# A change to a kernel

A Trainium2 kernel in raw Bass. Each change is traced through the code before it is run; then its result is given, and at the end why.

## The inputs

From the reference program:

~~~python
D_MODEL = 1024
BATCH = 1
SEQ = 512
DEPTH = 1
DEC_BATCH = 8
DEC_SEQ = 4
PAST_LEN = 4096
PAGE_SIZE = 128
D_MIX = D_MODEL
D_CONV = D_MIX // 2
CONV_GROUPS = 8
CONV_W = 3
D_MLSTM = D_MIX - D_CONV
MLSTM_HEADS = 4
MLSTM_DH = D_MLSTM // MLSTM_HEADS
MLSTM_CHUNK = 64
D_IN = 3 * D_CONV + 4 * D_MLSTM + 2 * MLSTM_HEADS
PEER_HEADS = 8
PEER_NKEYS = 128
PEER_NEXP = PEER_NKEYS * PEER_NKEYS
PEER_DKEY = 256
PEER_DHALF = PEER_DKEY // 2
PEER_TOPK = 16
PEER_BLOCK = 256
EPS = 1e-6
kernel_name = "hybrid_conv_mlstm_peer_adaln_step"
_drawn_inputs = setup_inputs
def setup_inputs(seed: int = 0) -> dict:
    key = jax.random.key(seed)
    ks = jax.random.split(key, 32)
    nrm = jax.random.normal
    f32 = jnp.float32
    D = D_MODEL
    return {
        "x_prompt": nrm(ks[0], (BATCH, SEQ, D), f32),
        "x_sample": nrm(ks[1], (DEC_BATCH, DEC_SEQ, D), f32),
        "c_prompt": nrm(ks[2], (BATCH, D), f32),
        "c_sample": nrm(ks[3], (DEC_BATCH, D), f32),
        "state_conv": 0.5 * nrm(ks[4], (DEPTH, DEC_BATCH, CONV_W - 1, D_CONV), f32),
        "state_mlstm_C": 0.1 * nrm(ks[5], (DEPTH, DEC_BATCH, MLSTM_HEADS, MLSTM_DH, MLSTM_DH), f32),
        "state_mlstm_n": 0.1 * nrm(ks[6], (DEPTH, DEC_BATCH, MLSTM_HEADS, MLSTM_DH), f32),
        "state_mlstm_m": 0.5 * nrm(ks[7], (DEPTH, DEC_BATCH, MLSTM_HEADS), f32),
        "w_mod": 0.5 * D ** -0.5 * nrm(ks[8], (DEPTH, D, 6 * D), f32),
        "b_mod": 0.02 * nrm(ks[9], (DEPTH, 6 * D), f32),
        "g_mix": 1.0 + 0.02 * nrm(ks[10], (DEPTH, D), f32),
        "w_in": D ** -0.5 * nrm(ks[11], (DEPTH, D, D_IN), f32),
        "w_conv": CONV_W ** -0.5 * nrm(ks[12], (DEPTH, CONV_W, D_CONV), f32),
        "b_i": 0.1 * nrm(ks[13], (DEPTH, MLSTM_HEADS), f32),
        "b_f": jnp.linspace(3.0, 6.0, MLSTM_HEADS, dtype=f32)[None, :] + 0.1 * nrm(ks[14], (DEPTH, MLSTM_HEADS), f32),
        "g_conv": 1.0 + 0.02 * nrm(ks[15], (DEPTH, D_CONV), f32),
        "g_mlstm": 1.0 + 0.02 * nrm(ks[16], (DEPTH, D_MLSTM), f32),
        "w_out": D_MIX ** -0.5 * nrm(ks[17], (DEPTH, D_MIX, D), f32),
        "g_ffn": 1.0 + 0.02 * nrm(ks[18], (DEPTH, D), f32),
        "w_pq": D ** -0.5 * nrm(ks[19], (DEPTH, D, PEER_HEADS * PEER_DKEY), f32),
        "sub_keys": PEER_DHALF ** -0.5 * nrm(ks[20], (DEPTH, 2, PEER_HEADS, PEER_NKEYS, PEER_DHALF), f32),
        "u_tab": D ** -0.5 * nrm(ks[21], (DEPTH, PEER_NEXP, D), f32),
        "v_tab": nrm(ks[22], (DEPTH, PEER_NEXP, D), f32),
        "g_final": 1.0 + 0.02 * nrm(ks[23], (D,), f32),
    }
def setup_inputs(seed=0):
    import zlib
    import numpy as np
    out = dict(_drawn_inputs(seed))
    spreads = {}
    factors = {'g_conv': 50.509, 'g_mlstm': 50.652, 'g_final': 25.113, 'g_ffn': 14.475}
    for name, (base, spread) in spreads.items():
        noise = np.random.default_rng([zlib.crc32(name.encode()), seed]).standard_normal(out[name].shape)
        drawn = base * np.exp(spread * noise) if base else spread * noise
        out[name] = __import__('jax').numpy.asarray(drawn.astype(out[name].dtype))
    for name, factor in factors.items():
        out[name] = (out[name] * factor).astype(out[name].dtype)
    return out
~~~

## The kernel

This version passes the check below. Parts that the changes do not touch are left out, as marked.

~~~python
from contextlib import ExitStack
import concourse.bass as bass
from concourse import mybir
F32 = mybir.dt.float32
F32R = mybir.dt.float32r
BF16 = mybir.dt.bfloat16
U32 = mybir.dt.uint32
ALU = mybir.AluOpType
ACT = mybir.ActivationFunctionType
AXX = mybir.AxisListType.X
P = 128
D = 1024
KT = D // P
TP = 512
NB, NL = 8, 4
TS = NB * NL
T = TP + TS
HF = T // 2
NH = 4
DH = 128
DC = 512
CT = DC // P
NSEQ = 1 + NB
# ... lines 24 to 27 left out
NMA, NMS, NMOD = 8, 20, 24
PAIR_AFTER = {n: NMA + i for i, n in enumerate((1, 2, 3, 5, 6, 7, 9, 10, 11, 13, 14, 15))}
NQ, NC, NOUT, NPQ = 16, 12, KT, HP
U_CONV = 1 + NQ
U_OUT = U_CONV + NC
U_PQ = U_OUT + NOUT
# ... lines 34 to 36 left out
GR = 32 + NH
# ... lines 38 to 61 left out
UG = 6
PB = P * TS // P
NDOT = P + PB
# ... lines 65 to 111 left out
def build(nc, a, o):
    with ExitStack() as ctx:
# ... lines 114 to 138 left out
        bmask = keep("bmask", [TS, NB])
# ... lines 140 to 144 left out
        sq = keep("sq", [P, 2, T])
        rs = keep("rs", [P, T])
        fsel = keep("fsel", [P, CT + NH, GR])
        dsel = keep("dsel", [P, NH, GR])
# ... lines 149 to 151 left out
        WS_AT = RAW_AT + RAW * 4096
# ... lines 153 to 156 left out
        C_AT = Z_AT + 34816
        TAIL = C_AT + 17408 + 8224 + 768
# ... lines 159 to 170 left out
        xc = at("xc", [P, CT, T], C_AT)
        bg = at("bg", [P, CT, T], C_AT + 8704)
        up = at("up", [P, CT, 2 + TP], C_AT + 17408)
        us = at("us", [P, CT, NB, 2 + NL], C_AT + 17408 + 8224)
# ... lines 175 to 186 left out
        bselr = at("bselr", [GR, NH, P], TAIL + 6 * 2176 + 256 + 2048, F32R)
        cp = at("cp", [P, CT, 2], WS_AT + 16384)
        cs = at("cs", [P, CT, NB, 2], WS_AT + 16384 + 32)
        grp = at("grp", [GR, T], TAIL + 2176)
        erow = at("erow", [GR, T], TAIL + 2 * 2176)
        drow = at("drow", [GR, T], TAIL + 3 * 2176)
        grHi = at("grHi", [GR, T], C_AT + 17408 + 2 * 2176, F32R)
        grLo = at("grLo", [GR, T], C_AT + 17408 + 3 * 2176, F32R)
# ... lines 195 to 203 left out
        ktok = mix("ktok", [P, NH + 1, DH])
        vtok = mix("vtok", [P, NH + 1, DH])
        vw = mix("vw", [P, NH, DH + 1])
        er = mix("er", [P, EW + TS])
        vsw = mix("vsw", [TS, DH])
        vsm = mix("vsm", [TS, NB, DH])
        csb = mix("csb", [P, NB, DH])
        cst = mix("cst", [P, NH, DH])
        wsm = mix("wsm", [TS, NB])
        npo = mix("npo", [P, NH])
        n0 = mix("n0", [P, NH, NB])
        at_ = TAIL + 6 * 2176 + 256
        wib = at("wib", [P, NH, TS + NB], at_)
# ... lines 217 to 219 left out
        nso = at("nso", [P, NH, NB], at_ + 1824)
        bsel = at("bsel", [8, CT, P], MIX_AT)
# ... lines 222 to 287 left out
        y_b = peer("y_b", [P, D])
        assert zp[0] - 4 * D >= Z_AT + KT * T * 4
        yo = at("yo", [P, KT, T], Z_AT)
        ga_dram = nc.dram_tensor("gelu_scratch", (NCH, P, TD), F32, kind="Internal").ap()
        gt_dram = nc.dram_tensor("gate_scratch", (NCH // 4, P, NTB, 4 * TB), F32, kind="Internal").ap()
        ps = ctx.enter_context(nc.psum_tensor("ps", [P, 8, 512], F32))
        def pair(n):
# ... lines 295 to 301 stand in the diff
        g_cols = flat[:, 6 * 512:6 * 512 + TD]
        iota_p = flat[:, 6 * 512 + TD:7 * 512]
        y_rows = h_rows
        def late_bank(n):
            return (0, 1, 6, 7)[n % 4]
        def sem(name):
            return ctx.enter_context(nc.semaphore(name))
# ... lines 309 to 336 left out
        s_convout = sem("conv_state_copied")
# ... lines 338 to 355 left out
        s_drow = sem("denominator_rows_ready")
        s_dsq = sem("denominator_term_ready")
        s_gsum = sem("group_mean_squares_ready")
        s_grow = sem("group_rows_ready")
        s_ghi = sem("group_rows_hi_ready")
        s_glo = sem("group_rows_lo_ready")
        s_gacc = sem("group_sums_added")
# ... lines 363 to 368 stand in the diff
        s_gsq = sem("group_square_ready")
        s_gst = sem("group_sum_done")
        s_grms = sem("group_rms_ready")
        s_y = sem("mixer_normed")
        s_x1 = sem("residual_added")
        s_key = sem("keys_landed")
# ... lines 375 to 417 left out
            def link(ins):
                n[0] += 1
                ins.then_inc(s, 1)
                eng.wait_ge(s, n[0])
# ... lines 422 to 426 left out
        def smp(ap):
            return ap.rearrange("p k (b l) -> p k b l", l=NL)
        def over(ap, n):
            return ap.unsqueeze(len(ap.shape)).broadcast_to(list(ap.shape) + [n])
        block = ctx.enter_context(nc.Block())
        @block.sync
        def _(sp):
            sp.dma_start(cT[:], a["cT"]).then_inc(s_cond, 16)
            def load(p):
                if p >= RAW:
                    kind, i, u = STREAM[p - RAW]
                    if kind == "unit":
# ... lines 439 to 444 left out
            for p in range(AT_UNIT[1]):
                load(p)
                if p == 1:
                    sp.dma_start(vec[:], a["vecs"]).then_inc(s_vec, 16)
                    sp.dma_start(small[:, 0:10], a["rows"]).then_inc(s_vec, 16)
            sp.dma_start(us[:, :, :, 0:2], a["sconv"]).then_inc(s_state, 16)
            sp.dma_start(n0[:], a["n0"]).then_inc(s_n0, 16)
            sp.dma_start(csb[:], a["C0"][:, 0]).then_inc(s_c0, 16)
            p = AT_UNIT[1]
            for h in range(NH):
# ... lines 455 to 458 left out
                sp.wait_ge(s_stc, h + 1)
                sp.dma_start(o["C_s"][:, h], csb[:]).then_inc(s_out, 16)
                if h + 1 < NH:
                    sp.wait_ge(s_out, 16 * (h + 1))
                    sp.dma_start(csb[:], a["C0"][:, h + 1]).then_inc(s_c0, 16)
            sp.dma_start(o["C_p"], cst[:]).then_inc(s_out, 16)
            sp.dma_start(o["n_p"], npo[:]).then_inc(s_out, 16)
            sp.dma_start(o["n_s"], nso[:]).then_inc(s_out, 16)
            sp.dma_start(o["m"], mout).then_inc(s_out, 16)
            sp.wait_ge(s_convout, 1)
            sp.dma_start(o["conv_p"], cp[:]).then_inc(s_out, 16)
            sp.dma_start(o["conv_s"], cs[:]).then_inc(s_out, 16)
            for q in range(p, AT_UNIT[U_PQ]):
                load(q)
            sp.wait_ge(s_gbc, CT + NH)
            sp.dma_start(keys[:], a["keys"]).then_inc(s_key, 16)
            for q in range(AT_UNIT[U_PQ], len(STREAM)):
# ... lines 476 to 515 left out
        def _(pool):
# ... lines 517 to 525 left out
            link(pool.affine_select(out=bsel[:], in_=bsel[:], compare_op=ALU.is_ge, fill=0.0, base=0,
                                    pattern=[[P, CT], [1, P]], channel_multiplier=-64))
            pool.affine_select(out=bsel[:], in_=bsel[:], compare_op=ALU.is_ge, fill=0.0, base=63,
                               pattern=[[-P, CT], [-1, P]], channel_multiplier=64)
# ... lines 530 to 538 left out
            link(pool.affine_select(out=bmask[:], in_=bmask[:], compare_op=ALU.is_ge, fill=0.0, base=0,
                                    pattern=[[-NL, NB]], channel_multiplier=1))
            pool.affine_select(out=bmask[:], in_=bmask[:], compare_op=ALU.is_ge, fill=0.0, base=NL - 1,
                               pattern=[[NL, NB]], channel_multiplier=-1)
            link(pool.affine_select(out=smask[:], in_=smask[:], compare_op=ALU.is_ge, fill=0.0, base=0,
                                    pattern=[[-NL, NB], [0, NL]], channel_multiplier=1))
            pool.affine_select(out=smask[:], in_=smask[:], compare_op=ALU.is_ge, fill=0.0, base=0,
                               pattern=[[1, TS]], channel_multiplier=-1).then_inc(s_const, 1)
            for p, (kind, i, u) in enumerate(STREAM):
                if kind == "unit":
                    pool.wait_ge(s_whi, i + 1)
                    pool.tensor_tensor(wLo[:, i % 2], raw[:, p % RAW], wHi[:, i % 2].bitcast(F32),
                                       ALU.subtract).then_inc(s_wlo, 1)
                elif NMA <= i < NMS:
# ... lines 553 to 555 left out
                    pool.tensor_tensor(mLo[:, u], raw[:, p % RAW], mHi[:, i % 2, u].bitcast(F32),
                                       ALU.subtract).then_inc(s_mlo, 1)
            def lo_part(n):
                pool.wait_ge(s_thi, n + 1)
                pool.tensor_tensor(tLo[:, n % SPL], tab[:, n % TABS], tHi[:, n % SPL].bitcast(F32), ALU.subtract).then_inc(s_tlo, 1)
# ... lines 561 to 571 left out
                for q in gathers(n):
                    gather(q)
        @block.tensor
        def _(pe):
            mm = nc.tensor.matmul
            def square_sum(r):
                pe.wait_ge(s_ssq, KT * (r + 1))
# ... lines 579 to 589 stand in the diff
                    for w, x, first, end in ((lo, hHi, k == 0, False), (hi, hHi, False, False),
                                             (hi, hLo, False, k == KT - 1)):
                        for h in range(2):
                            last = mm(pair(n)[:, h], w, x[:, k, h * HF:(h + 1) * HF], start=first, stop=end)
                last.then_inc(s_pj, 1)
            def mod_bank(m):
                if m < NMA:
                    return m % 2
                return 4 + m % 2 if m < NMS else 6
            def mod_rows(m):
# ... lines 600 to 607 left out
                for k in range(KT):
                    last = mm(ps[0:NSEQ, mod_bank(m), 0:2 * P], cT[:, k, :], raw[:, p:p + 2, k, :], start=(k == 0), stop=(k == KT - 1))
                last.then_inc(s_modp, 1)
            def mod_rows_split(m):
                pe.wait_ge(s_mlo, 2 * (m - NMA + 1))
                pe.wait_ge(s_modr, m - 1)
                for k in range(KT):
                    for w in (mLo, mHi[:, m % 2]):
                        last = mm(ps[0:2 * NSEQ, mod_bank(m), 0:2 * P], c2[:, k, :], w[:, :, k, :],
                                  start=(k == 0 and w is mLo), stop=(k == KT - 1 and w is not mLo))
                last.then_inc(s_modp, 1)
            def mod_columns(m):
                bank, c = (6 if m < NMA // 2 else m // 2, 18 * (m % 4 if m < NMA // 2 else m % 2)) if m < NMA else (7, 18 * (m - (NMA if m < NMS else NMS)))
                pe.wait_ge(s_modr, m + 1)
                for u in range(2):
                    if NMA <= m < NMS:
                        last = mm(ps[:, bank, c + NSEQ * u:c + NSEQ * (u + 1)], mrow2[:, m % 2, u * P:(u + 1) * P], ident2[:],
                                  start=True, stop=True)
                    else:
                        last = mm(ps[:, bank, c + NSEQ * u:c + NSEQ * (u + 1)], mrow[:, m % 2, u * P:(u + 1) * P],
# ... lines 628 to 639 left out
            unit(0, 0, 0)
            pe.wait_ge(s_c2, 1)
            for n in range(1, U_CONV):
                unit(n, max(n - 1, 0))
                m = PAIR_AFTER.get(n - 1)
                if m is not None:
                    mod_columns(m)
                m = PAIR_AFTER.get(n)
                if m is not None:
                    mod_rows_split(m)
                if n == 13:
                    pe.wait_ge(s_rows, 1)
                    pe.wait_ge(s_rowx, 1)
                    for h in range(NH):
                        mm(ps[:, 6, 40 * h:40 * h + TS + NB], sel[:, h, :], small[:, 10:50], start=True, stop=True)
                    for w, src in enumerate((row_r, row_li)):
                        for i in range(NH + 1):
                            m = P if i < NH else TS
                            c = 160 + (w * (NH + 1) + i) * NH
                            last = nc.tensor.transpose(ps[0:m, 6, c:c + NH], src[0:NH, i * P:i * P + m], ident[0:NH, 0:NH])
                    last.then_inc(s_col, 1)
            def conv_unit(n):
# ... lines 662 to 673 stand in the diff
                    pe.wait_ge(s_colc, 1)
                else:
                    pe.wait_ge(s_stc, h)
                for i in range(NH):
                    nc.tensor.transpose(ps[:, 3, i * P:(i + 1) * P], zk[:, h, i * P:(i + 1) * P], ident[:])
                    nc.tensor.transpose(ps[:, 4, i * P:(i + 1) * P], zv[:, h, i * P:(i + 1) * P], ident[:])
                nc.tensor.transpose(ps[0:TS, 2, 0:P], zk[:, h, TP:T], ident[:])
                nc.tensor.transpose(ps[0:TS, 2, P:2 * P], zv[:, h, TP:T], ident[:]).then_inc(s_tok, 1)
                mm(ps[:, 6, :], sel[:, h, :], row_m[:, 0:TP], start=True, stop=True)
                mm(ps[:, 5, 320:320 + TS], sel[:, h, :], row_m[:, TP:T], start=True, stop=True).then_inc(s_bc, 1)
# ... lines 684 to 686 left out
                for i, (b, c) in enumerate(((3, 0), (4, 0), (5, 0), (4, 384))):
                    mm(ps[:, b, c:c + TP - i * P], zk[:, h, i * P:(i + 1) * P], zq[:, h, i * P:TP], start=True, stop=True)
                mm(ps[0:TS, 5, 256:256 + TS], zk[:, h, TP:T], zq[:, h, TP:T], start=True, stop=True).then_inc(s_sp, 1)
# ... lines 690 to 695 left out
                for i in range(NH):
                    mm(ps[:, 6, i * P:TP], vtok[:, i, :], er[:, EOFF[i]:EOFF[i] + TP - i * P],
# ... lines 698 to 700 left out
                for b in range(NB):
                    mm(ps[:, 2, 256 + b * NL:256 + (b + 1) * NL], csb[:, b, :], qwi[:, h, b * NL:(b + 1) * NL],
                       start=(b == 0), stop=False)
                mm(ps[:, 2, 256:256 + TS], vtok[0:TS, NH, :], er[0:TS, EW:EW + TS], start=False, stop=True).then_inc(s_num, 1)
                if h == 0:
                    pe.wait_ge(s_mods, 1)
                for i in range(NH):
                    mm(ps[0:GR, 7, i * P:TP], dsel[:, h, :], er[:, EOFF[i]:EOFF[i] + TP - i * P],
                       start=(h == 0 and i == 0), stop=(h == NH - 1 and i == NH - 1))
# ... lines 710 to 739 stand in the diff
            mod_columns(NMS)
            mod_rows(NMS + 2)
            mod_columns(NMS + 1)
            mod_rows(NMS + 3)
            mod_columns(NMS + 2)
            mod_columns(NMS + 3)
            def query(j):
                n = U_PQ + j
                unit(n, n - 1, 2 * KT if j == 0 else None)
            def key_scores(j):
                pe.wait_ge(s_ev, U_PQ + j + 1)
# ... lines 751 to 755 left out
                for i, t0 in enumerate(STILES):
                    mm(ps[:, b, i * P:(i + 1) * P], qT[:, j % 2, t0:t0 + P], keys[:, j, :], start=True, stop=True)
                mm(ps[:, b + 1, 0:P], q_b[:, j % 2], keys[:, j, :], start=True, stop=True).then_inc(s_scp, 1)
# ... lines 759 to 765 left out
            def sparse_h(parts):
                for k in range(KT):
                    for i in range(2):
                        last = mm(h_rows[:, k * P:(k + 1) * P], parts[i][:, k], identR[:], start=(i == 0), stop=(i == 1))
                last.then_inc(s_hr, 1)
            def product(n, hi_in, lo_in, bank, ready=None):
                pe.wait_ge(s_tlo, n + 1)
                for k in range(KT):
                    hi, lo = tHi[:, n % SPL, k, :], tLo[:, n % SPL, k, :]
                    if ready is not None:
                        pe.wait_ge(s_alo, ready + k)
                    for w, x, first, end in ((lo, hi_in, k == 0, False), (hi, hi_in, False, False),
                                             (hi, lo_in, False, k == KT - 1)):
                        last = mm(ps[:, bank, 0:TD], w, x[:, k, 0:TD], start=first, stop=end)
                last.then_inc(s_prod, 1)
            def gate_product(st):
                pe.wait_ge(s_oh, st + 1)
                for part in range(2):
# ... lines 784 to 786 left out
                    for t in range(4):
                        last = mm(ps[:, GATE_BANKS[i % 3], t * P:(t + 1) * P], oh2[:, st % 2, 4 * part + t, :],
# ... lines 789 to 809 left out
            for n in range(NCH, NT):
# ... lines 811 to 818 left out
                if n == N_FOLD:
                    pe.wait_ge(s_yb, 1)
                    pe.wait_ge(s_flush, n - NCH - 1)
                    for k in range(KT):
                        last = mm(ps[:, late_bank(n + 2), k * TS:(k + 1) * TS], y_b[:, k * P:(k + 1) * P], fold[:],
# ... lines 824 to 832 left out
        def _(act):
            link = linker(act, s_ach)
            f = nc.scalar.activation
            def square(r, k):
# ... lines 837 to 840 left out
                f(sq[:, k % 2], xT[:, k], ACT.Square).then_inc(s_sq, 1)
            def rms(r):
                act.wait_ge(s_nrm, r + 1)
                f(rs[:].rearrange("p (h t) -> p h t", h=2), ps[:, 4:6, 0:HF], ACT.Sqrt, bias=eps[:], scale=1.0 / D).then_inc(s_rms, 1)
            def hi_part(n):
# ... lines 846 to 851 left out
                nc.scalar.copy(wHi[:, n % 2], raw[:, p % RAW]).then_inc(s_whi, 1)
            def h_hi_samples(r, k0, k1):
                act.wait_ge(s_smp, 3 if r else k0 // 4 + 1)
                nc.scalar.copy(hHi[:, k0:k1, TP:T], hf[:, k0:k1, TP:T]).then_inc(s_hhs, 1)
# ... lines 856 to 861 left out
            act.sem_inc(s_gelu, 2)
# ... lines 863 to 866 left out
            def mod_rows_out(m):
# ... lines 868 to 870 left out
                rows, n = (mrow2, 2 * NSEQ) if NMA <= m < NMS else (mrow, NSEQ)
                b = m % 2 if m < NMA else 4 + m % 2 if m < NMS else 6
                f(rows[:, m % 2], ps[0:n, b, 0:2 * P], ACT.Identity).then_inc(s_modr, 1)
            def mod_hi(m):
# ... lines 875 to 878 left out
                for u in range(2):
                    p = AT_MOD[m, u]
                    act.wait_ge(s_raw[p % RAW], 16 * (p // RAW + 1))
                    nc.scalar.copy(mHi[:, m % 2, u], raw[:, p % RAW]).then_inc(s_mhi, 1)
# ... lines 883 to 904 left out
            for n in range(1, U_CONV):
                kind, i = (n - 1) // 4, (n - 1) % 4
                evacuate(n, dest[kind][:, i], ACT.Sigmoid if kind == 3 else ACT.Identity, DH ** -0.5 if kind == 1 else 1.0)
# ... lines 908 to 920 left out
                if n == 14:
                    act.wait_ge(s_col, 1)
                    f(wib[:].rearrange("p h c -> p (h c)"), ps[:, 6, 0:NH * (TS + NB)], ACT.Identity)
                    rows = ps[:, 6, 160:200].rearrange("p (w i h) -> p w i h", w=2, h=NH)
                    f(rcol[:, :, 0:NH, :], rows[:, :, 0:NH, :], ACT.Identity)
                    f(rcol[0:TS, :, NH, :], rows[0:TS, :, NH, :], ACT.Identity).then_inc(s_colc, 1)
            def conv_out(n):
                if n is None:
                    return
                i, kind = (n - U_CONV) // 3, (n - U_CONV) % 3
                if kind == 1:
                    act.wait_ge(s_pj, n + 1)
                    f(up[:, i, 2:2 + HF], ps[:, 0, 0:HF], ACT.Identity)
                    f(up[:, i, 2 + HF:2 + TP], ps[:, 1, 0:TP - HF], ACT.Identity)
                    f(us[:, i, :, 2:2 + NL], ps[:, 1, TP - HF:HF].rearrange("p (b l) -> p b l", l=NL),
                      ACT.Identity).then_inc(s_ev, 1)
                else:
                    evacuate(n, (xc if kind == 0 else bg)[:, i])
                hi_part(n + 2)
            def group_squares(i):
# ... lines 941 to 947 stand in the diff
                act.wait_ge(s_tok, h + 1)
                if h:
                    act.wait_ge(s_stp, h)
                f(ktok[:, 0:NH, :], ps[:, 3, :].rearrange("p (i d) -> p i d", i=NH), ACT.Identity)
                f(vtok[:, 0:NH, :], ps[:, 4, :].rearrange("p (i d) -> p i d", i=NH), ACT.Identity)
                f(ktok[0:TS, NH, :], ps[0:TS, 2, 0:P], ACT.Identity)
# ... lines 954 to 959 left out
                conv_out(AFTER_T[h])
                conv_out(AFTER_S[h])
                conv_out(AFTER_D[h])
                conv_out(AFTER_ST[h])
            f(idle[:, 0:1], eps[:], ACT.Sqrt)
            group_squares(NH - 1)
# ... lines 966 to 974 stand in the diff
            for n in range(U_OUT, U_PQ):
                k = n - U_OUT
                evacuate(n, hf[:, k])
                if k:
                    square(1, k - 1)
                if n + 2 <= U_PQ:
# ... lines 981 to 992 left out
            hi_part(U_PQ + 1)
            def t_hi(n):
                act.wait_ge(s_tab[n % TABS], 16 * (n // TABS + 1))
                nc.scalar.copy(tHi[:, n % SPL], tab[:, n % TABS]).then_inc(s_thi, 1)
            def gelu_copy(c):
# ... lines 998 to 1002 left out
                nc.scalar.copy(ps[:, 4 + c % 2, 0:TD], kept[:, (c + 1) % GRP] if c < 2 * GRP else gin[:, c % 4]).then_inc(s_gcp, 1)
            def act_hi(c):
                act.wait_ge(s_a32, c + 1)
                nc.scalar.copy(actHi[c // GRP % 2][:, c % GRP], ps[:, 4 + c % 2, 0:TD]).then_inc(s_ahi, 1)
# ... lines 1007 to 1011 left out
            for j in range(HP):
                act.wait_ge(s_pj, U_PQ + j + 1)
                rows = pair(U_PQ + j)
                f(q_b[:, j % 2].rearrange("p (g t) -> p g t", g=4), rows[:, 1, HF - TS:HF].unsqueeze(1).broadcast_to([P, 4, TS]),
                  ACT.Identity)
                evacuate(U_PQ + j, qT[:, j % 2])
                hi_part(U_PQ + j + 2)
# ... lines 1019 to 1027 left out
            for i, x in enumerate((hHi, hLo)):
                last = nc.scalar.copy(h_b[:, i].rearrange("p k (g t) -> p k g t", g=4),
# ... lines 1030 to 1032 left out
            def gate_store(b, i):
                q = slice(i * NCH // 16, (i + 1) * NCH // 16)
# ... lines 1035 to 1074 left out
            for n in range(NCH, NT):
# ... lines 1076 to 1086 left out
                if n == N_GELU + 1:
                    f(idle[:, 1:2], eps[:], ACT.Sqrt)
# ... lines 1089 to 1094 left out
        def _(v):
            link = linker(v, s_dch)
            tt, tsc, stt = nc.vector.tensor_tensor, nc.vector.tensor_scalar, nc.vector.scalar_tensor_tensor
            def add_square(r, k):
                v.wait_ge(s_sq, KT * r + k + 1)
                if k == 0:
                    nc.vector.tensor_copy(rs[:], sq[:, 0]).then_inc(s_ssq, 1)
                else:
                    v.wait_ge(s_ssq, KT * r + k)
                    tt(rs[:], rs[:], sq[:, k % 2], ALU.add).then_inc(s_ssq, 1)
            def sample_mod(r, func, m):
                hs = smp(hf[:, :, TP:T])
                return tt(hs, hs, over(m, NL), func)
            def norm_tile(r, k):
                stt(hf[:, k, 0:TP], xT[:, k, 0:TP], amod[:, r, k, 0:1], rs[:, 0:TP], ALU.mult, ALU.mult).then_inc(s_xn, 1)
            def lo_tile(r, k):
                v.wait_ge(s_hhi, (2 * KT if r else 0) + k + 1)
                stt(hLo[:, k, 0:TP], hf[:, k, 0:TP], mod[:, 3 * r * KT + k, 0:1], hHi[:, k, 0:TP].bitcast(F32),
                    ALU.add, ALU.subtract).then_inc(s_hlo, 1)
            def normed_samples():
                link(nc.vector.reciprocal(rs[:], rs[:]))
                link(tt(hf[:, :, TP:T], xT[:, :, TP:T], rs[:, TP:T].unsqueeze(1).broadcast_to([P, KT, TS]), ALU.mult))
            def shift_samples(r, k0, k1):
                hs = smp(hf[:, k0:k1, TP:T])
                tt(hs, hs, over(mod[:, 3 * r * KT + k0:3 * r * KT + k1, 1:NSEQ], NL), ALU.add).then_inc(s_smp, 1)
            def lo_samples(r, k0, k1):
                v.wait_ge(s_hhs, 3 if r else k0 // 4 + 1)
                tt(hLo[:, k0:k1, TP:T], hf[:, k0:k1, TP:T], hHi[:, k0:k1, TP:T].bitcast(F32), ALU.subtract)
            def make_first_h():
# ... lines 1124 to 1127 left out
                link(stt(amod[:, 0], mod[:, KT:2 * KT], 1.0, over(span("g_mix"), NSEQ), ALU.add, ALU.mult))
# ... lines 1129 to 1151 left out
            def mod_part(k0, k1, bank, c):
                link(tt(mod[:, k0:k1], ps[:, bank, c:c + (k1 - k0) * NSEQ].rearrange("p (k s) -> p k s", s=NSEQ),
                        over(vec[:, VEC["b_mod"][0] + k0:VEC["b_mod"][0] + k1], NSEQ), ALU.add))
# ... lines 1155 to 1157 left out
            for i in range(CT):
                for q in range(2):
                    nc.vector.memset(fsel[64 * q:64 * q + 64, i, 2 * i + q:2 * i + q + 1], 1.0 / 64)
            for h in range(NH):
                nc.vector.memset(fsel[:, CT + h, 32 + h:33 + h], 1.0 / DH)
# ... lines 1163 to 1165 left out
            nc.vector.tensor_copy(bselr[32:GR], sel[:])
            link(nc.vector.tensor_copy(bselr[0:8], bsel[:]))
# ... lines 1168 to 1170 left out
            tt(c2[:, :, NSEQ:], cT[:], c2[:, :, 0:NSEQ].bitcast(F32), ALU.subtract).then_inc(s_c2, 1)
# ... lines 1172 to 1178 left out
            nc.vector.memset(row_z[:, TP:T].rearrange("p (b l) -> p b l", l=NL)[:, :, 0:1], 0.0)
            v.wait_ge(s_ev, 1)
            link(nc.vector.tensor_copy(row_lf[:], row_li[32:32 + NH, :]))
            tsc(row_li[0:NH], row_li[0:NH], gbias[:, 0:1], None, ALU.add)
            link(tsc(row_lf[:], row_lf[:], gbias[:, 1:2], None, ALU.add))
            stt(row_t[:], row_lf[:], -1.0, row_lf[:], ALU.mult, ALU.min).then_inc(s_rowa, 1)
            v.wait_ge(s_rowe, 1)
            link(stt(row_lf[:], row_lf[:], 0.0, row_t[:], ALU.min, ALU.subtract))
            link(nc.vector.tensor_tensor_scan(row_b[:], row_z, row_lf[:], 0.0, ALU.mult, ALU.add))
            tsc(row_z, row_z, 1.0, BIG, ALU.subtract, ALU.mult)
            link(tt(row_r[:], row_li[0:NH], row_b[:], ALU.subtract))
            link(nc.vector.tensor_copy(row_t[:], row_r[:]))
            tsc(row_t[:, 0:1], row_r[:, 0:1], 0.0, None, ALU.max)
            first = row_t[:, TP:T].rearrange("p (b l) -> p b l", l=NL)[:, :, 0]
            link(tt(first, first, m0, ALU.max))
            link(nc.vector.tensor_tensor_scan(row_m[:], row_z, row_t[:], 0.0, ALU.add, ALU.max))
            ms = row_m[:, TP:T].rearrange("p (b l) -> p b l", l=NL)
            ml = ms[:, :, NL - 1]
            rsm = row_r[:, TP:T].rearrange("p (b l) -> p b l", l=NL)
            link(tt(row_t[:], row_b[:], row_m[:], ALU.add))
            nc.vector.tensor_copy(mout[:, 0:1], row_t[:, TP - 1:TP])
            nc.vector.tensor_copy(mout[:, 1:NSEQ], row_t[:, TP:T].rearrange("p (b l) -> p b l", l=NL)[:, :, NL - 1])
            tsc(row_li[0:NH, 0:TP], row_r[:, 0:TP], row_m[:, TP - 1:TP], None, ALU.subtract)
            tt(row_li[0:NH, TP:T].rearrange("p (b l) -> p b l", l=NL), rsm, over(ml, NL), ALU.subtract)
            tt(wold, m0, ml, ALU.subtract)
            tt(wi.rearrange("p (b l) -> p b l", l=NL), over(m0, NL), ms, ALU.subtract).then_inc(s_rows, 1)
            gv = grp[:].rearrange("p (h t) -> p h t", h=2)
            v.wait_ge(s_rowx, 1)
            nc.vector.memset(drow[:], 0.0)
            nc.vector.tensor_copy(erow[32:GR], row_t[:])
            link(nc.vector.memset(grp[:], EPS))
            link(nc.vector.memset(grp[32:GR], 0.0))
            v.wait_ge(s_n0, 16)
            v.wait_ge(s_colc, 1)
            link(tt(qwi[:], zq[:, :, TP:T], wib[:, :, 0:TS], ALU.mult))
            tt(smp(qn[:]), smp(qwi[:]), over(n0[:], NL), ALU.mult).then_inc(s_qn, 1)
            v.wait_ge(s_modt, NMS)
            mod_part(2 * KT, 5 * KT, 7, 0)
            nc.vector.memset(up[:, :, 0:2], 0.0)
            link(stt(amod[:, 1], mod[:, 4 * KT:5 * KT], 1.0, over(span("g_ffn"), NSEQ), ALU.add, ALU.mult))
            v.sem_inc(s_mods, 1)
            def conv(i):
                v.wait_ge(s_ev, U_CONV + 3 * (i + 1))
                if i == 0:
                    v.wait_ge(s_state, 16)
                yp, ys = xc[:, i, 0:TP], xc[:, i, TP:T].rearrange("p (b l) -> p b l", l=NL)
                tt(up[:, i, 2:2 + TP], up[:, i, 2:2 + TP], yp, ALU.mult)
                link(tt(us[:, i, :, 2:2 + NL], us[:, i, :, 2:2 + NL], ys, ALU.mult))
                for j in range(3):
                    w = col("w_conv", j * CT + i)
                    if j == 0:
                        tsc(yp, up[:, i, j:j + TP], w, None, ALU.mult)
                        last = tsc(ys, us[:, i, :, j:j + NL], w, None, ALU.mult)
                    else:
                        stt(yp, up[:, i, j:j + TP], w, yp, ALU.mult, ALU.add)
                        last = stt(ys, us[:, i, :, j:j + NL], w, ys, ALU.mult, ALU.add)
                    link(last)
                tt(xc[:, i], xc[:, i], bg[:, i], ALU.mult).then_inc(s_conv, 1)
            def group_add(i):
# ... lines 1238 to 1243 stand in the diff
                v.wait_ge(s_bc, h + 1)
                for i in range(NH):
                    tsc(er[:, EOFF[i]:EOFF[i] + TP - i * P], ps[:, 6, i * P:TP], rcol[:, 0, i, h:h + 1], 0.0,
                        ALU.subtract, ALU.max)
                tsc(er[0:TS, EW:EW + TS], ps[0:TS, 5, 320:320 + TS], rcol[0:TS, 0, NH, h:h + 1], 0.0,
                    ALU.subtract, ALU.max).then_inc(s_er, 1)
                v.wait_ge(s_tokc, h + 1)
                if h:
                    v.wait_ge(s_stp, h)
                tt(vw[:, :, 0:DH], vtok[:, 0:NH, :], over(rcol[:, 1, 0:NH, h], DH), ALU.mult)
                nc.vector.tensor_copy(vw[:, :, DH], rcol[:, 1, 0:NH, h])
                tsc(wsm[:], bmask[:], rcol[0:TS, 1, NH, h:h + 1], None, ALU.mult)
                link(tsc(vsw[:], vtok[0:TS, NH, :], rcol[0:TS, 1, NH, h:h + 1], None, ALU.mult))
                tt(vsm[:], vsw[:].unsqueeze(1).broadcast_to([TS, NB, DH]), over(bmask[:], DH), ALU.mult).then_inc(s_vw, 1)
# ... lines 1258 to 1261 left out
                link(tt(er[0:TS, EW:EW + TS], er[0:TS, EW:EW + TS], smask[:], ALU.mult))
                if h:
                    group_add(h - 1)
                v.wait_ge(s_sp, h + 1)
                for i, (b, c) in enumerate(((3, 0), (4, 0), (5, 0), (4, 384))):
                    e = er[:, EOFF[i]:EOFF[i] + TP - i * P]
                    tt(e, e, ps[:, b, c:c + TP - i * P], ALU.mult)
# ... lines 1269 to 1303 stand in the diff
            for i in range(CT + NH):
                v.wait_ge(s_gbc, i + 1)
                y = (xc if i < CT else zq)[:, i % 4].rearrange("p (h t) -> p h t", h=2)
                stt(y, y, col("g_conv", i) if i < CT else col("g_mlstm", i - CT), bcast_pair(i),
# ... lines 1308 to 1313 stand in the diff
                xs = xT[:, k, TP:T].rearrange("p (b l) -> p b l", l=NL)
                ms_ = hf[:, k, TP:T].rearrange("p (b l) -> p b l", l=NL)
                stt(xT[:, k, 0:TP], hf[:, k, 0:TP], mod[:, 2 * KT + k, 0:1], xT[:, k, 0:TP], ALU.mult, ALU.add)
                link(tt(ms_, ms_, over(mod[:, 2 * KT + k, 1:NSEQ], NL), ALU.mult))
                tt(xs, xs, ms_, ALU.add).then_inc(s_x1, 1)
                if k:
                    add_square(1, k - 1)
# ... lines 1321 to 1324 left out
            def dot(q):
                slot = q % UG
                v.wait_ge(s_ug[slot], 16 * (q // UG + 1))
                stt(ug[:, slot], ug[:, slot], 1.0, h_rows, ALU.mult, ALU.mult, accum_out=a_s[:, q:q + 1]).then_inc(s_item, 1)
            def row_add(q):
                slot, k = q % UG, q - NDOT
                v.wait_ge(s_ug[slot], 16 * (q // UG + 1))
                if k in (0, PB):
                    tsc(y_rows, ug[:, slot], act_s[:, k:k + 1], None, ALU.mult).then_inc(s_item, 1)
                else:
                    v.wait_ge(s_item, q)
                    stt(y_rows, ug[:, slot], act_s[:, k:k + 1], y_rows, ALU.mult, ALU.add).then_inc(s_item, 1)
            def sparse(until):
                while items[0] < until:
# ... lines 1339 to 1345 left out
                    if q == NDOT + PB:
                        v.wait_ge(s_item, q)
                        link(nc.vector.tensor_copy(y_b[:], y_rows))
                        v.sem_inc(s_yb, 1)
                    (dot if q < NDOT else row_add)(q)
                    items[0] = q + 1
                    if q == NDOT - 1:
                        v.wait_ge(s_item, NDOT)
                        v.sem_inc(s_as, 1)
            v.wait_ge(s_modt, NMOD)
            mod_part(5 * KT, 6 * KT, 7, 0)
            v.sem_inc(s_mods, 1)
# ... lines 1358 to 1379 left out
            def retrieve(nh, m, x, top, where, some):
# ... lines 1381 to 1385 left out
                tt(cand_[:, :, 0:16], halves[:, :, 0, 0:1].broadcast_to([P, nh, PK]), halves[:, :, 1, :], ALU.add)
                link(tt(cand_[:, :, 16:RAGGED].rearrange("p h (a b) -> p h a b", b=8), over(halves[:, :, 0, 1:PK], 8),
                        halves[:, :, 1, 0:8].unsqueeze(2).broadcast_to([P, nh, PK - 1, 8]), ALU.add))
# ... lines 1389 to 1406 left out
                tt(top.rearrange("p (h k) -> p h k", k=PK), tcur_, over(tcur_[:, :, 0], PK),
                   ALU.subtract).then_inc(s_top, 1)
                link(tsc(pab_, pos_, 8.0, 8.0, ALU.max, ALU.subtract))
# ... lines 1410 to 1413 left out
                link(stt(pabf_[:, 1], pabf_[:, 0], -8.0, pabf_[:, 1], ALU.mult, ALU.add))
# ... lines 1415 to 1417 left out
                link(tt(by_rank[1], by_head[1], pcut_.rearrange("p (h k) -> p k h", k=PK), ALU.subtract))
                some(6)
                both = (eqa[:, :, 0:nk], eqb[:, :, 0:nk])
                for w, e in enumerate(both):
                    last = tt(e, ranks[:, :, 0:nk], pick[:, w, 0:nk].unsqueeze(1).broadcast_to([P, PK, nk]), ALU.is_equal)
                link(last)
                for w, e in enumerate(both):
# ... lines 1425 to 1428 left out
                for n in (8, 4, 2):
                    for e in both:
                        last = tt(e[:, 0:n], e[:, 0:n], e[:, n:2 * n], ALU.add)
                    link(last)
                for w, e in enumerate(both):
                    last = tt(where[w].rearrange("p (h k) -> p k h", k=PK), e[:, 0].rearrange("p (k h) -> p k h", h=nh),
                              e[:, 1].rearrange("p (k h) -> p k h", h=nh), ALU.add)
                link(last)
            def indices(out, where):
                stt(out, where[0], float(NKEY), where[1], ALU.mult, ALU.add).then_inc(s_eidx, 1)
# ... lines 1439 to 1453 left out
            nc.vector.tensor_reduce(ssum[:, 0:NST * PH], w_, AXX, ALU.add)
            link(nc.vector.tensor_reduce(ssum[:, NST * PH:], w_b, AXX, ALU.add))
            link(nc.vector.reciprocal(ssum[:], ssum[:]))
            tt(w_b, w_b, over(ssum[:, NST * PH:], PK), ALU.mult)
            tt(w_, w_, over(ssum[:, 0:NST * PH], PK), ALU.mult).then_inc(s_best, 1)
# ... lines 1459 to 1464 left out
            def one_hots(st):
                at_ = slice(STEP_TOK * st, STEP_TOK * (st + 1))
# ... lines 1467 to 1469 left out
                tt(oh2[:, st % 2], keys_, over(idx12[:, 1, at_], P), ALU.is_equal)
                if st:
                    v.wait_ge(s_oh, st)
                link(tt(oh1[:], keys_, over(idx12[:, 0, at_], P), ALU.is_equal))
                tt(w1[:, st % 2], oh1[:], over(g_cols[:, at_], P), ALU.mult).then_inc(s_oh, 1)
# ... lines 1475 to 1486 left out
            def act_lo(c):
                v.wait_ge(s_ahi, c + 1)
                g, k = c // GRP % 2, c % GRP
                tt(actLo[g][:, k], ps[:, 4 + c % 2, 0:TD], actHi[g][:, k].bitcast(F32), ALU.subtract).then_inc(s_alo, 1)
# ... lines 1491 to 1497 left out
            def flush(s):
# ... lines 1499 to 1502 left out
                stt(xT[:, k, 0:TD], ps[:, late_bank(s), 0:TD], mod[:, 5 * KT + k, 0:1], xT[:, k, 0:TD],
                    ALU.mult, ALU.add).then_inc(s_flush, 1)
            def sparse_out(k):
                return stt(xT[:, k, TD:TP], y_rows[:, k * P:(k + 1) * P], mod[:, 5 * KT + k, 0:1], xT[:, k, TD:TP], ALU.mult, ALU.add)
            def samples_out():
                v.wait_ge(s_fold, 1)
                b = late_bank(N_FOLD + 2)
                link(tt(smp(ysm[:]), smp(ps[:, b, 0:KT * TS].rearrange("p (k t) -> p k t", t=TS)),
                        over(mod[:, 5 * KT:6 * KT, 1:NSEQ], NL), ALU.mult))
                v.sem_inc(s_ysum, 1)
                return tt(xT[:, :, TP:T], xT[:, :, TP:T], ysm[:], ALU.add)
            for s in range(NCH):
# ... lines 1515 to 1527 left out
                if s >= S_YX + 1:
# ... lines 1529 to 1533 left out
                    v.sem_inc(s_x1, 2 if s < S_YX + 3 else 1)
# ... lines 1535 to 1538 left out
            v.sem_inc(s_x1, 1)
# ... lines 1540 to 1545 left out
def kernel(**inputs):
# ... lines 1547 to 1558 left out
    conv = units(w_in[:, 0:3 * DC]).reshape(3, CT, P, KT, P)[[0, 2, 1]].transpose(1, 0, 2, 3, 4).reshape(NC, P, KT, P)
    unit = np.concatenate([units(gates), units(w_in[:, 3 * DC:3584]), conv, units(i["w_out"][0]), units(i["w_pq"][0])])
# ... lines 1561 to 1595 left out
~~~

## The check

Each version is built for the chip and then run in the instruction-level simulator with its race detector on. The run must end, and the outputs must be finite and agree with the reference within bounds. A version can fail by a data race, a semaphore race, a deadlock, NaN or inf, wrong values, a read of memory that it has not written, or a refusal by the build. The simulator fills memory that was never written with NaN and refuses most reads of bytes that still belong to an earlier tile. The race detector takes semaphore waits and drains, with what follows from them, as order. Queue order serves between TensorE's matmuls and transposes, except in the row-tile case below; on another engine it does not order a compute instruction's write after an earlier compute instruction's read, whatever the distance. It also counts as data races, when nothing orders them, two engines on one PSUM bank and 32-partition quadrant, reads included; two matmuls from different row tiles of one tiling mode into one bank and quadrant; and two Pool instructions in which different Q7 cores both read or both write the same 16 partitions, the cores being counted from each operand's start partition. A wait on an engine's compute instruction covers its earlier compute instructions. Most reads of SBUF or PSUM bytes last written under another tensor's name are refused, padding included.

## Change 1, to the kernel above

~~~diff
--- before.py
+++ after.py
@@ -295,7 +295,7 @@
             s = 0 if U_CONV <= n < U_OUT else 2 * (n % 2)
             return ps[:, s:s + 2, 0:HF]
         def bcast_pair(i):
-            s = 2 * i if i < 2 else 4 + 2 * (i % 2)
+            s = 6 * (i % 2)
             return ps[:, s:s + 2, 0:HF]
         flat = ps[:].rearrange("p b n -> p (b n)")
         h_rows = flat[:, 2 * 512:4 * 512]
@@ -363,6 +363,7 @@
         s_gbc = sem("group_rows_broadcast")
         s_hm = sem("head_output_ready")
         s_vw = sem("weighted_values_ready")
+        s_nst = sem("last_head_state_rows_read")
         s_stp = sem("state_product_done")
         s_stc = sem("state_ready")
         s_c0 = sem("c0_landed")
@@ -579,11 +580,13 @@
                 for h in range(2):
                     last = mm(ps[:, 4 + h, 0:HF], ones[:], rs[:, h * HF:(h + 1) * HF], start=True, stop=True)
                 last.then_inc(s_nrm, 1)
-            def unit(n, free, made=None):
+            def unit(n, free, made=None, ahead=None):
                 pe.wait_ge(s_wlo, n + 1)
                 if free:
                     pe.wait_ge(s_ev, free)
                 for k in range(KT):
+                    if ahead is not None and k + 2 < KT:
+                        ahead(k + 2)
                     if made is not None:
                         pe.wait_ge(s_hlo, made + k + 1)
                     hi, lo = wHi[:, n % 2, k, :], wLo[:, n % 2, k, :]
@@ -662,12 +665,32 @@
                 if n is not None:
                     unit(n, n)
             def group_sum(i):
-                pe.wait_ge(s_gsq, i + 1)
                 for slot, src in ((0, i), (1, CT + i)):
+                    pe.wait_ge(s_gsq, 2 * i + slot + 1)
                     for q in range(2):
                         last = mm(ps[0:GR, q, 0:HF], fsel[:, src, :], sq[:, slot, q * HF:(q + 1) * HF],
                                   start=(slot == 0), stop=(slot == 1))
                 last.then_inc(s_gst, 1)
+            def state_product(h, small_bank, banks):
+                pe.wait_ge(s_vw, h + 1)
+                pe.wait_ge(s_hm, h + 1)
+                for i in range(NH):
+                    mm(small_bank[:, 0:DH + 1], ktok[:, i, :], vw[:, i, :], start=(i == 0), stop=(i == NH - 1))
+                mm(small_bank[:, 136:136 + NB], ktok[0:TS, NH, :], wsm[:], start=True, stop=True)
+                for i, b in enumerate(banks):
+                    last = mm(ps[:, b, :], ktok[0:TS, NH, :], vsm[:, 4 * i:4 * i + 4, :], start=True, stop=True)
+                last.then_inc(s_stp, 1)
+            def group_rows_out(i):
+                if i >= 2:
+                    pe.wait_ge(s_y, i - 1)
+                rows = slice(0, 8) if i < CT else slice(32, GR)
+                for h in range(2):
+                    if i == 0:
+                        pe.wait_ge(s_glo, h + 1)
+                    for x in (grHi, grLo):
+                        last = mm(bcast_pair(i)[:, h], bselr[rows, i % 4, :], x[rows, h * HF:(h + 1) * HF],
+                                  start=(x is grHi), stop=(x is grLo))
+                last.then_inc(s_gbc, 1)
             for h in range(NH):
                 if h == 0:
                     pe.wait_ge(s_ev, U_CONV)
@@ -710,30 +733,20 @@
                 mm(ps[0:GR, 5, 288:288 + TS], dsel[:, h, :], qn[:, h, :], start=True, stop=False)
                 mm(ps[0:GR, 5, 288:288 + TS], dsel[0:TS, h, :], er[0:TS, EW:EW + TS], start=False, stop=True).then_inc(s_den, 1)
                 conv_unit(AFTER_D[h])
-                pe.wait_ge(s_vw, h + 1)
-                pe.wait_ge(s_hm, h + 1)
-                for i in range(NH):
-                    mm(ps[:, 2, 0:DH + 1], ktok[:, i, :], vw[:, i, :], start=(i == 0), stop=(i == NH - 1))
-                mm(ps[:, 2, 136:136 + NB], ktok[0:TS, NH, :], wsm[:], start=True, stop=True)
-                for i, b in enumerate((3, 4)):
-                    last = mm(ps[:, b, :], ktok[0:TS, NH, :], vsm[:, 4 * i:4 * i + 4, :], start=True, stop=True)
-                last.then_inc(s_stp, 1)
+                if h < NH - 1:
+                    state_product(h, ps[:, 2], (3, 4))
                 conv_unit(AFTER_ST[h])
             pe.wait_ge(s_ev, U_OUT)
             group_sum(NH - 1)
-            pe.wait_ge(s_glo, 1)
+            pe.wait_ge(s_drow, 1)
+            state_product(NH - 1, ps[:, 6], (4, 5))
+            group_rows_out(0)
+            pe.wait_ge(s_nst, 1)
+            group_rows_out(1)
+            unit(U_OUT, U_OUT, KT, group_rows_out)
+            for n in range(U_OUT + 1, U_PQ):
+                unit(n, max(n - 1, U_OUT))
             pe.wait_ge(s_stc, NH)
-            for i in range(CT + NH):
-                if i >= 4:
-                    pe.wait_ge(s_y, i - 1)
-                rows = slice(0, 8) if i < CT else slice(32, GR)
-                for x in (grHi, grLo):
-                    for h in range(2):
-                        last = mm(bcast_pair(i)[:, h], bselr[rows, i % 4, :], x[rows, h * HF:(h + 1) * HF],
-                                  start=(x is grHi), stop=(x is grLo))
-                last.then_inc(s_gbc, 1)
-            for n in range(U_OUT, U_PQ):
-                unit(n, max(n - 1, U_OUT), KT if n == U_OUT else None)
             mod_rows(NMS)
             square_sum(1)
             mod_rows(NMS + 1)
@@ -941,7 +954,7 @@
                 act.wait_ge(s_conv, i + 1)
                 if i:
                     act.wait_ge(s_gst, i)
-                f(sq[:, 0], xc[:, i], ACT.Square)
+                f(sq[:, 0], xc[:, i], ACT.Square).then_inc(s_gsq, 1)
                 act.wait_ge(s_hm, i + 1)
                 f(sq[:, 1], zq[:, i], ACT.Square).then_inc(s_gsq, 1)
             for h in range(NH):
@@ -966,9 +979,11 @@
             act.wait_ge(s_drow, 1)
             f(drow[32:GR], drow[32:GR], ACT.Square, scale=EPS ** 0.5).then_inc(s_dsq, 1)
             act.wait_ge(s_gsum, 1)
-            f(grp[:], grp[:], ACT.Sqrt).then_inc(s_grms, 1)
-            act.wait_ge(s_grow, 1)
-            nc.scalar.copy(grHi[:], grp[:]).then_inc(s_ghi, 1)
+            for h in range(2):
+                f(grp[:, h * HF:(h + 1) * HF], grp[:, h * HF:(h + 1) * HF], ACT.Sqrt).then_inc(s_grms, 1)
+            for h in range(2):
+                act.wait_ge(s_grow, h + 1)
+                nc.scalar.copy(grHi[:, h * HF:(h + 1) * HF], grp[:, h * HF:(h + 1) * HF]).then_inc(s_ghi, 1)
             for k in range(KT):
                 act.wait_ge(s_y, k + 1)
                 nc.scalar.copy(hHi[:, k], (xc if k < CT else zq)[:, k % 4]).then_inc(s_hhi, 1)
@@ -1238,6 +1253,10 @@
                 v.wait_ge(s_gst, i + 1)
                 link(tt(gv, gv, ps[0:GR, 0:2, 0:HF], ALU.add))
                 v.sem_inc(s_gacc, 1)
+            def small_state(h, bank):
+                nc.vector.tensor_copy(cst[:, h], bank[:, 0:DH])
+                nc.vector.tensor_copy(npo[:, h:h + 1], bank[:, DH:DH + 1])
+                return tt(nso[:, h], nso[:, h], bank[:, 136:136 + NB], ALU.add)
             for h in range(NH):
                 if h:
                     v.wait_ge(s_den, h)
@@ -1269,35 +1288,42 @@
                 tt(er[0:TS, EW:EW + TS], er[0:TS, EW:EW + TS], ps[0:TS, 5, 256:256 + TS], ALU.mult).then_inc(s_p, 1)
                 if h == NH - 1:
                     conv(h)
-                    nc.vector.tensor_copy(cp[:], up[:, :, TP:TP + 2])
-                    nc.vector.tensor_copy(cs[:], us[:, :, :, NL:NL + 2]).then_inc(s_convout, 1)
                 v.wait_ge(s_num, h + 1)
                 tt(zq[:, h, 0:TP], ps[:, 6, :], zo[:, h, 0:TP], ALU.mult)
                 tt(zq[:, h, TP:T], ps[:, 2, 256:256 + TS], zo[:, h, TP:T], ALU.mult).then_inc(s_hm, 1)
                 v.wait_ge(s_den, h + 1)
-                tt(drow[32:GR, TP:T], drow[32:GR, TP:T], ps[32:GR, 5, 288:288 + TS], ALU.add)
+                last = tt(drow[32:GR, TP:T], drow[32:GR, TP:T], ps[32:GR, 5, 288:288 + TS], ALU.add)
+                if h == NH - 1:
+                    link(last)
+                    break
                 tt(nso[:, h], n0[:, h], wib[:, h, TS:TS + NB], ALU.mult)
                 link(tt(csb[:], csb[:], over(wib[:, h, TS:TS + NB], DH), ALU.mult))
                 v.wait_ge(s_stp, h + 1)
                 tt(csb[:, 0:4], csb[:, 0:4], ps[:, 3, :].rearrange("p (b d) -> p b d", b=4), ALU.add)
-                nc.vector.tensor_copy(cst[:, h], ps[:, 2, 0:DH])
-                nc.vector.tensor_copy(npo[:, h:h + 1], ps[:, 2, DH:DH + 1])
-                tt(nso[:, h], nso[:, h], ps[:, 2, 136:136 + NB], ALU.add)
+                small_state(h, ps[:, 2])
                 tt(csb[:, 4:8], csb[:, 4:8], ps[:, 4, :].rearrange("p (b d) -> p b d", b=4), ALU.add).then_inc(s_stc, 1)
-                if h < NH - 1:
-                    conv(h)
+                conv(h)
             dp, dsm = drow[32:GR, 0:TP], drow[32:GR, TP:T]
             tt(dp, erow[32:GR, 0:TP], ps[32:GR, 7, :], ALU.max)
             link(stt(dsm, dsm, -1.0, dsm, ALU.mult, ALU.max))
             tt(dsm, erow[32:GR, TP:T], dsm, ALU.max)
             stt(dp, ps[32:GR, 7, :], -1.0, dp, ALU.mult, ALU.max).then_inc(s_drow, 1)
+            tt(nso[:, NH - 1], n0[:, NH - 1], wib[:, NH - 1, TS:TS + NB], ALU.mult)
+            v.wait_ge(s_dsq, 1)
+            link(tt(grp[32:GR], grp[32:GR], drow[32:GR], ALU.add))
             group_add(NH - 1)
-            v.wait_ge(s_dsq, 1)
-            tt(grp[32:GR], grp[32:GR], drow[32:GR], ALU.add).then_inc(s_gsum, 1)
-            v.wait_ge(s_grms, 1)
-            nc.vector.reciprocal(grp[:], grp[:]).then_inc(s_grow, 1)
-            v.wait_ge(s_ghi, 1)
-            tt(grLo[:], grp[:], grHi[:].bitcast(F32), ALU.subtract).then_inc(s_glo, 1)
+            v.sem_inc(s_gsum, 1)
+            nc.vector.tensor_copy(cp[:], up[:, :, TP:TP + 2])
+            nc.vector.tensor_copy(cs[:], us[:, :, :, NL:NL + 2]).then_inc(s_convout, 1)
+            for h in range(2):
+                v.wait_ge(s_grms, h + 1)
+                nc.vector.reciprocal(grp[:, h * HF:(h + 1) * HF], grp[:, h * HF:(h + 1) * HF]).then_inc(s_grow, 1)
+            for h in range(2):
+                v.wait_ge(s_ghi, h + 1)
+                tt(grLo[:, h * HF:(h + 1) * HF], grp[:, h * HF:(h + 1) * HF],
+                   grHi[:, h * HF:(h + 1) * HF].bitcast(F32), ALU.subtract).then_inc(s_glo, 1)
+            v.wait_ge(s_stp, NH)
+            small_state(NH - 1, ps[:, 6]).then_inc(s_nst, 1)
             def mixer_lo(k):
                 v.wait_ge(s_hhi, KT + k + 1)
                 tt(hLo[:, k], (xc if k < CT else zq)[:, k % 4], hHi[:, k].bitcast(F32), ALU.subtract).then_inc(s_hlo, 1)
@@ -1308,6 +1334,10 @@
                     ALU.mult, ALU.mult).then_inc(s_y, 1)
                 if i:
                     mixer_lo(i - 1)
+                if i == 2:
+                    link(tt(csb[:], csb[:], over(wib[:, NH - 1, TS:TS + NB], DH), ALU.mult))
+                    tt(csb[:, 0:4], csb[:, 0:4], ps[:, 4, :].rearrange("p (b d) -> p b d", b=4), ALU.add)
+                    tt(csb[:, 4:8], csb[:, 4:8], ps[:, 5, :].rearrange("p (b d) -> p b d", b=4), ALU.add).then_inc(s_stc, 1)
             mixer_lo(KT - 1)
             for k in range(KT):
                 v.wait_ge(s_ev, U_OUT + k + 1)
~~~

### Trace

**Step 1, the hunks.**
- `bcast_pair`: banks 0,1 for even i, 6,7 for odd i.
- New semaphore `s_nst`.
- `unit`: gains the callback `ahead(k + 2)`.
- `group_sum`: waits `s_gsq` 2i+1, then 2i+2; banks 0,1.
- New `state_product` and `group_rows_out`. The last head's product moves to banks 6, 4, 5, after `group_sum(3)`. The broadcasts interleave with unit 29, and `s_stc` NH is waited after the output units.
- ACT: one more `s_gsq` increment; Sqrt and `grHi` in halves of 272 columns.
- DVE: `small_state`; head 3 breaks early; `cp`/`cs` copies, the `n0` product, the `s_dsq` add and `group_add(3)` are reordered; halves for `grp`/`grLo`; the csb work goes to i == 2.

**Step 2, counts of `s_gsq`.** Each `group_squares(i)` now gives two: 2i+1 after `sq[:, 0]`, 2i+2 after `sq[:, 1]`. `group_sum(3)` waits 7, then 8. Can slot 0 now overwrite banks 0,1 while `group_add(i-1)` reads them? The first square waits `s_conv` i+1. `conv(i)` stands after `group_add(i - 1)` in head i, for i = 1, 2 and for i = 3 (before `s_hm`). `s_conv` therefore covers that read.

**Step 3, last state product.** Bank 6 held numerators, read by DVE before `s_hm` 4, which `state_product` waits. Bank 4's scores were read before that. Bank 5's denominator slice is read by `last = tt(drow[32:GR, TP:T]...)`, and PE waits `s_drow` 1, a later DVE instruction. Bank 7 is read by the `dp` instructions, the last of which carries `s_drow`. All four banks are quiet. In bank 6, columns 0:129 finish accumulating before the `start=True` at 136:144, so the cleared bits harm nothing.

**Step 4, denominator rows.** The head 3 add is linked before `break`. `dsm` is then read after that link, and the following `link(stt(dsm...))` covers the `dp` write before `stt(dp...)` rereads it. `nso[:, 3]` gets its n0 product; the next `link(tt(grp[32:GR]...))` is a later DVE instruction and is waited, so the later `nso` add sees it. The grp additions only change order; `group_add` links, then `sem_inc(s_gsum, 1)` follows.

**Step 5, halves and aliasing.** ACT: Sqrt 0 gives `s_grms` 1, Sqrt 1 gives 2. DVE reciprocals wait 1 and 2; ACT copies wait `s_grow` 1 and 2; `grLo` waits `s_ghi` 1 and 2. `group_rows_out(0)` waits `s_glo` 1, then 2. Each half is complete before its matmuls.
`grHi` spans C_AT+17408+4352 to +6528 and `grLo` +6528 to +8704, over `up` (8224 bytes) and the start of `us`. The moved `cp`/`cs` copies read those. They precede the reciprocals on DVE, and `s_grow` 1 covers them for ACT; `grLo` on DVE waits `s_ghi`, which follows `s_grow`. No overwrite comes early.

**Step 6, broadcasts.** i=0 uses banks 0,1: `group_add(3)` read them before `s_gsum`, an ancestor of `s_glo`. i=1 uses 6,7: `s_nst` comes from `small_state`, which reads bank 6. In unit 29, k=0 calls `ahead(2)`, which waits `s_y` 1, so read 0 is over. k=5 calls `ahead(7)`, which waits `s_y` 6, so read 5 is over. That makes eight calls, i = 0..7. Row tiles change from partition 0 to 32 at i=4: it follows i=2 in banks 0,1 after `s_y` 3, and i=5 follows i=3 after `s_y` 4. Both are ordered by semaphore, which different row tiles in one bank require according to the Trainium skill, PSUM page.

**Step 7, can unit 29 and DVE lock?** At k, PE needs `s_hlo` 8+k+1, from `mixer_lo(k)`, issued at i=k+1, which needs `s_gbc` k+2. At k=0 that is 2, already given; at k=5, 7, given by `ahead(6)` at k=4; at k=7, `mixer_lo(7)` follows the loop. ACT's `s_hhi` needs only `s_y`. No cycle arises here.

**Step 8, banks after.** Unit 29 uses banks 2,3 (29 % 2 = 1); both were read before `s_hm` 4. Unit 30 uses 0,1; the i=6 read precedes `s_hlo` 16, waited at k=7. `mod_rows(20)` uses bank 6, read at i=7, also before `s_hlo` 16. `square_sum(1)` uses 4,5, after `s_stc` 4 at i == 2. hHi/hLo slices are overwritten before the csb work, but they were live throughout the heads beside csb, so they are separate storage. hf evacuation follows `s_hlo` 16, hence the csb work.

**Step 9, SP.** SP waits `s_stc` 4 before the remaining weight loads, and `s_stc` 4 now needs unit 29's first k step. Is unit 29 loaded earlier? `conv_out(27)` runs `hi_part(29)` before `conv_out(28)`, whose evacuation gives `s_ev` 29; `conv(3)` needs that before `s_hm` 4, and the old `s_stc` 4 followed. Raw 29 is therefore issued before that wait in the passing version.
Unit 30 is less settled. `conv_out(28)` ends with `hi_part(30)`, before `group_squares(3)`; PE's `group_sum(3)` now precedes the last state product. If SP loads unit 30 only after `s_stc` 4, ACT, PE, DVE and SP would form a cycle. The load bounds inside the head loop (lines 455 to 458) are left out. The look-ahead of two units makes a load through 30 in head 3 plausible, but nothing printed proves it.

**Step 10, output stores and keys.** `cst`, `npo` and `nso` stores follow SP's `s_stc` 4; `small_state` precedes it on DVE. `conv_p` waits `s_convout`. Keys load after `s_gbc` 8, which rests on `s_y` 6, later than the i == 2 work, so `wib` and csb compute reads are over. csb: `link` precedes both adds, and the last add carries `s_stc`.

**Step 11, weighing.** No printed line shows a fault. The riskiest new access is the broadcast of i=1 into bank 6 after the state rows, closed by `pe.wait_ge(s_nst, 1)`. The residual risk is a deadlock through unit 30's load in unprinted lines. The forecast is a pass.

Verdict before the run: it passes the check (chance of passing: 77 in 100).

### Result

The version passed the check. It also gave the right result on a Trainium2 chip.

## Why change 1 passed

A near version failed with a data race:

~~~text
PsumBankConflict: PSUM bank conflict (core 0): DVE READ(ps) and the earlier PE WRITE(ps) both use PSUM bank 6, partitions 0-31, and nothing orders them: the earlier instruction is PE instruction #1912 and engine DVE is only synchronized with PE instructions through #1904.
Prior Instruction I-5318 :  PE Matmult out=[dt.float32@ps_set+3072:[[4096, 128], [1, 272]]] in=[dt.float32r@grLo_95_set:[[544, 8], [1, 272]], dt.float32r@bselr_88_set+384:[[512, 8], [1, 128]]] start_tensor_calc=False stop_tensor_calc=True tile_size=(32, 128) tile_position=(0, 0) 
[cut]
~~~

From that version to this one (the hunks that bear on the fault; 2 others are left out):

~~~diff
--- before.py
+++ after.py
@@ -364,4 +364,5 @@
         s_hm = sem("head_output_ready")
         s_vw = sem("weighted_values_ready")
+        s_nst = sem("last_head_state_rows_read")
         s_stp = sem("state_product_done")
         s_stc = sem("state_ready")
@@ -739,6 +740,7 @@
             group_sum(NH - 1)
             pe.wait_ge(s_drow, 1)
-            state_product(NH - 1, ps[:, 6, 320:512], (4, 5))
+            state_product(NH - 1, ps[:, 6], (4, 5))
             group_rows_out(0)
+            pe.wait_ge(s_nst, 1)
             group_rows_out(1)
             unit(U_OUT, U_OUT, KT, group_rows_out)
@@ -1252,13 +1254,8 @@
                 link(tt(gv, gv, ps[0:GR, 0:2, 0:HF], ALU.add))
                 v.sem_inc(s_gacc, 1)
-            def state_update(h, small_bank, banks):
-                tt(nso[:, h], n0[:, h], wib[:, h, TS:TS + NB], ALU.mult)
-                link(tt(csb[:], csb[:], over(wib[:, h, TS:TS + NB], DH), ALU.mult))
-                v.wait_ge(s_stp, h + 1)
-                tt(csb[:, 0:4], csb[:, 0:4], ps[:, banks[0], :].rearrange("p (b d) -> p b d", b=4), ALU.add)
-                nc.vector.tensor_copy(cst[:, h], small_bank[:, 0:DH])
-                nc.vector.tensor_copy(npo[:, h:h + 1], small_bank[:, DH:DH + 1])
-                tt(nso[:, h], nso[:, h], small_bank[:, 136:136 + NB], ALU.add)
-                tt(csb[:, 4:8], csb[:, 4:8], ps[:, banks[1], :].rearrange("p (b d) -> p b d", b=4), ALU.add).then_inc(s_stc, 1)
+            def small_state(h, bank):
+                nc.vector.tensor_copy(cst[:, h], bank[:, 0:DH])
+                nc.vector.tensor_copy(npo[:, h:h + 1], bank[:, DH:DH + 1])
+                return tt(nso[:, h], nso[:, h], bank[:, 136:136 + NB], ALU.add)
             for h in range(NH):
                 if h:
@@ -1320,4 +1323,6 @@
                 tt(grLo[:, h * HF:(h + 1) * HF], grp[:, h * HF:(h + 1) * HF],
                    grHi[:, h * HF:(h + 1) * HF].bitcast(F32), ALU.subtract).then_inc(s_glo, 1)
+            v.wait_ge(s_stp, NH)
+            small_state(NH - 1, ps[:, 6]).then_inc(s_nst, 1)
             def mixer_lo(k):
                 v.wait_ge(s_hhi, KT + k + 1)
@@ -1331,5 +1336,7 @@
                     mixer_lo(i - 1)
                 if i == 2:
-                    state_update(NH - 1, ps[:, 6, 320:512], (4, 5))
+                    link(tt(csb[:], csb[:], over(wib[:, NH - 1, TS:TS + NB], DH), ALU.mult))
+                    tt(csb[:, 0:4], csb[:, 0:4], ps[:, 4, :].rearrange("p (b d) -> p b d", b=4), ALU.add)
+                    tt(csb[:, 4:8], csb[:, 4:8], ps[:, 5, :].rearrange("p (b d) -> p b d", b=4), ALU.add).then_inc(s_stc, 1)
             mixer_lo(KT - 1)
             for k in range(KT):
~~~

The easiest break is bank 6: it holds the last head's small state results, and odd broadcasts write it too. PE may write broadcast 3 there after `s_y` 2, while DVE is still at i == 2. Here `small_state(NH - 1, ps[:, 6]).then_inc(s_nst, 1)` finishes those reads before the DVE broadcast loop, and `pe.wait_ge(s_nst, 1)` holds back broadcast 1, hence broadcast 3. The state work at i == 2 reads only banks 4 and 5.

The near version kept the results in `ps[:, 6, 320:512]` and read them at i == 2. The message names a `grLo` matmul to `ps_set+3072`, bank 6 (6 × 512), first half, as PE #1912, with DVE synchronized through #1904. From the last matmul of broadcast 2 (`s_gbc` 3) come six unit matmuls for k = 0, then `grHi` and `grLo` of broadcast 3: eight instructions. The operand `bselr_88_set+384` over 8 partitions is `bselr[0:8, 3, :]` (384 = 3 × 128), so the write is broadcast 3's. Broadcast 1 would already be covered by `s_gbc` 3.

Disjoint columns do not help. The deciding rule, in the message and in the Trainium skill's PSUM page, is that two engines on one bank and quadrant must be ordered. The near version on a chip: not run.

The trace in hindsight. The forecast was right. Steps 6 and 11 decided it with `pe.wait_ge(s_nst, 1)`. Against the state rows they name only broadcast 1; the near failure is broadcast 3, which the same wait covers because `small_state` precedes the DVE broadcast loop. Step 9 rested on left-out load bounds; the simulator and chip runs both ended, so the feared cycle through unit 30's load does not occur. Step 8 inferred from use that hHi/hLo and csb are separate storage, their addresses being unprinted; the passing check agrees.

To carry over. When a PSUM result is parked in spare columns of a bank that another engine later reuses, list every later write to that bank up to the last read, including ones issued an iteration ahead, and find the semaphore that orders each.
